# A change to a kernel

A Trainium2 kernel in Tile. Each change is traced through the code before it is run; then its result is given, and at the end why.

## The inputs

From the reference program:

~~~python
D_MODEL = 1024
BATCH = 1
SEQ = 256
DEPTH = 2
HEAD_DIM = 64
ROPE_THETA = 10000.0
NORM_EPS = 1e-6
NEG_INF = -1e30
D_FF = 4 * D_MODEL
Q_BLOCK = 128
MAX_POS_OFFSET = 4096
MLA_HEADS = 8
MLA_Q_RANK = 384
MLA_KV_RANK = 256
MLA_NOPE = 64
MLA_ROPE = 32
MLA_V = 64
DIL_CONFIGS = ((128, 1), (512, 4), (2048, 16))
DIL_GROUPS = len(DIL_CONFIGS)
DIL_HEADS = 4
DIFF_HEADS = 4
DIFF_DIM = 64
MOBA_HEADS = 8
MOBA_BLOCK = 256
MOBA_TOPK = 3
MOBA_Q_CHUNK = 32
N_EVEN = (DEPTH + 1) // 2
N_ODD = DEPTH // 2
EVEN_IN = MLA_Q_RANK + MLA_KV_RANK + MLA_ROPE + 3 * DIL_GROUPS * DIL_HEADS * HEAD_DIM
EVEN_OUT = MLA_HEADS * MLA_V + DIL_HEADS * HEAD_DIM
ODD_IN = 3 * DIFF_HEADS * 2 * DIFF_DIM + 3 * MOBA_HEADS * HEAD_DIM
ODD_OUT = DIFF_HEADS * 2 * DIFF_DIM + MOBA_HEADS * HEAD_DIM
GRID_W = 64
CTX_LEN = 256
N_EVEN_2 = (DEPTH + 1) // 2
N_ODD_2 = DEPTH // 2
C_HYENA = D_MODEL // 2
C_NA = D_MODEL - C_HYENA
NA_HEAD_DIM = 32
NA_HEADS = C_NA // NA_HEAD_DIM
NA_WIN_R = 8
def setup_inputs(seed=0):
    out = dict(first_inputs(seed))
    for name, value in second_inputs(seed + 1).items():
        if name != "x":
            out[name + "_2"] = value
    return out
def setup_inputs(seed=0):
    import zlib
    import numpy as np
    out = dict(_drawn_inputs(seed))
    spreads = {}
    factors = {'mla_q_lat_norm': 3.303,
     'mla_q_norm': 2.969,
     'mla_k_norm': 2.714,
     'dil_q_norm': 4.504,
     'dil_k_norm': 3.349,
     'diff_k_norm': 4.126,
     'moba_q_norm': 3.867,
     'moba_k_norm': 4.651,
     'hy_short_b_2': 2.991,
     'hy_f_freq_2': 4.273,
     'na_rpb_2': 8.479,
     'final_g_2': 8.3,
     'b_router_2': 2.951}
    for name, (base, spread) in spreads.items():
        noise = np.random.default_rng([zlib.crc32(name.encode()), seed]).standard_normal(out[name].shape)
        drawn = base * np.exp(spread * noise) if base else spread * noise
        out[name] = __import__('jax').numpy.asarray(drawn.astype(out[name].dtype))
    for name, factor in factors.items():
        out[name] = (out[name] * factor).astype(out[name].dtype)
    return out
~~~

## The kernel

This version passes the check below. Parts that the changes do not touch are left out, as marked.

~~~python
import math
from contextlib import ExitStack, closing
from functools import partial
from itertools import chain
import numpy as np
import concourse.bass as bass
import concourse.tile as tile
from concourse import mybir
F32 = mybir.dt.float32
F32R = mybir.dt.float32r
BF = mybir.dt.bfloat16
I32 = mybir.dt.int32
# ... lines 13 to 16 left out
D = 1024
# ... lines 18 to 21 left out
SUB = 1024
NE = 8
# ... lines 24 to 34 left out
def packed(w, width, mode):
    out = []
    for m in w:
        K, N = m.shape
        m = m.reshape(K // 128, 128, N)
        for c0 in range(0, N, width):
            c = m[:, :, c0:c0 + width]
            if mode == "k":
                per = 2 * max(1, SUB // c.shape[2])
# ... lines 44 to 47 left out
def packed_ada(w):
    out = []
    for m in w:
        for p in range(6):
            b = m[:, p * D:(p + 1) * D]
            out.append((b if p in (2, 5) else b.T).reshape(4, 2, 128, D).transpose(0, 2, 1, 3).ravel())
# ... lines 54 to 72 left out
    ph = 2 * np.pi * ((n[:, None] * n[None, :]) % 256) / 256
# ... lines 74 to 84 left out
def brow(ap, off, n, parts=128):
    return bass.AP(tensor=ap.tensor, offset=ap.offset + off, ap=[[0, parts], [1, n]])
def dram(ap, off, dims):
    return bass.AP(tensor=ap.tensor, offset=ap.offset + off, ap=dims)
# ... lines 89 to 91 left out
def lagged(*lists):
    out = []
    n = len(lists[0])
    for i in range(n + len(lists) - 1):
        for s, l in enumerate(lists):
# ... lines 97 to 108 left out
class Chunk:
    def __init__(self, key, src, nk, cols, mode):
        self.key, self.src, self.nk, self.cols, self.mode = key, src, nk, cols, mode
        self.raw, self.parts = {}, {}
        if mode == "k":
            self.per = max(1, SUB // cols)
# ... lines 115 to 123 left out
        self.held = False
        self.raw = {}
class Net:
    def __init__(self, ctx, tc, I, C, out, probe=None, stop=None):
        self.ctx, self.tc, self.nc = ctx, tc, tc.nc
        self.I, self.C, self.out = I, C, out
# ... lines 130 to 133 left out
        self.room, self.pools = [], 0
# ... lines 135 to 141 left out
    def order(self, i, name="w"):
        self.tc.stamp_issue_order_token(i.ins, name)
# ... lines 144 to 146 left out
    def setup_stream(self, groups):
        self.seq, self.keys, self.held = [], {}, set()
        for main, side, *late in groups:
# ... lines 150 to 152 left out
            if late:
                late[1] = [it.key for it, _ in m].index(late[1])
                h = len(self.seq) + late[1] + len(s) - late[0]
                self.held |= set(range(h, h + late[0]))
            self.seq += spread(m, s, *late)
        self.pos = 0
# ... lines 159 to 162 left out
    def fetch(self, it, j):
        self.room.append(self.room.pop(0))
        raw = self.room[-1]()
        j0, j1 = j, min(j + 2, it.n)
        if isinstance(it, Ada):
            v = raw.rearrange("p (k c) -> p k c", k=2)
            self.order(self.nc.sync.dma_start(raw, dram(it.src[0], it.src[1] + j * 128 * D, [[2 * SUB, 128], [1, 2 * SUB]])))
# ... lines 170 to 176 left out
            k0, k1, c0, c1 = 0, it.nk, j0 * 128, j1 * 128
            o = 128 * it.nk * c0
        m = (k1 - k0) * (c1 - c0)
        self.order(self.nc.sync.dma_start(raw[:, :m], dram(it.src[0], it.src[1] + o, [[m, 128], [1, m]])))
        v = raw[:, :m].rearrange("p (k c) -> p k c", k=k1 - k0)
        for i in range(j0, j1):
            if it.mode == "k":
                it.raw[i] = v[:, i * it.per - k0:min(k1, (i + 1) * it.per) - k0, :]
            else:
                it.raw[i] = v[:, :, i * 128 - c0:(i + 1) * 128 - c0]
# ... lines 187 to 193 stand in the diff
            self.done += 1
            if j % 2 == 0:
                self.fetch(it, j)
            src = it.raw.pop(j)
            if isinstance(it, Ada):
                self.ada_part(it, j, src)
                continue
            self.flush(AGE)
            _, nk, nc_ = src.shape
            hi = self.ws.tile([128, SUB], F32R, name="whi", tag="whi")
            lo = self.ws.tile([128, SUB], F32R, name="wlo", tag="wlo")
# ... lines 205 to 214 left out
    def w(self, key, kb, c0, n, ahead=None):
# ... lines 216 to 219 left out
        while not (self.seq[self.pos][0] is it and self.seq[self.pos][1] == j):
            self.pos += 1
            assert self.pos < len(self.seq), key
        p = self.pos + 1
# ... lines 224 to 233 left out
    def ada_part(self, it, j, src):
        nc = self.nc
        if not it.row:
            if j == 0:
                it.acc = [self.sm.tile([128, 8], F32, name="msum", tag="msum") for _ in it.runs]
            for r, (vec, (dst, bias, plus)) in enumerate(it.runs):
                acc = it.acc[r]
                out = src if r == len(it.runs) - 1 else self.new_acc()
                self.order(nc.vector.scalar_tensor_tensor(out, src, 1.0, self.crow[vec], op0=ALU.mult, op1=ALU.mult,
                                                          accum_out=acc[:, j:j + 1]))
# ... lines 244 to 254 left out
        if j == 0:
            self.order(nc.scalar.activation(it.acc, src, AF.Copy, scale=c))
# ... lines 257 to 260 left out
        def finish(tiles=None):
            ends = []
            for h in range(2):
                s = slice(h * 512, (h + 1) * 512)
                ps = tiles[h] if tiles else self.ps.tile([128, 512], F32, name="pt", tag="t")
                nc.tensor.matmul(ps, self.ones, it.acc[:, s], start=True, stop=True)
                end = partial(nc.vector.tensor_tensor, out.t[:, s], ps, out.t[:, s], ALU.add)
                if tiles:
                    ends.append(end)
                else:
                    self.order(end())
            return ends
        self.pend.append((self.done, finish, it))
# ... lines 274 to 289 left out
    def scale(self, P, s):
# ... lines 291 to 294 left out
    def rstd(self, dst, ss, n, eps=EPS):
# ... lines 296 to 304 left out
        o(v.tensor_scalar(dst.bitcast(I32), a.bitcast(I32), -0.5, 1597463007.0, op0=ALU.mult, op1=ALU.add))
# ... lines 306 to 326 left out
    def rms(self, x, sq, use, also=None):
        v, o = self.nc.vector, self.order
        ops = []
        for t in range(2):
            ss = self.sm.tile([128, 2], F32, name="ss", tag="ss")
            for hf in range(2):
                o(self.nc.scalar.activation(sq[:, t], x[:, t, hf * 512:(hf + 1) * 512], AF.Square, scale=D ** -0.5,
                                            accum_out=ss[:, hf:hf + 1]))
# ... lines 335 to 337 left out
            ops.append((ss, [w[:, i:i + 1] for i in range(6)]))
        for ss, (a, y, u, b, c, z) in ops:
            o(v.tensor_scalar(a, ss[:, 0:1], ss[:, 1:2], EPS, op0=ALU.add, op1=ALU.add))
            o(v.tensor_scalar(y.bitcast(I32), a.bitcast(I32), -0.5, 1597463007.0, op0=ALU.mult, op1=ALU.add))
# ... lines 342 to 352 left out
    def diag(self, x, tag="xn", bufs=1, keep=None):
        w = self.big.tile([128, D], F32, name="dg", tag=tag, bufs=bufs)
        dg = w[:, 0:256].rearrange("p (a b) -> p a b", a=2)
        sq = w[:, None, 512:].to_broadcast([128, 2, 512])
# ... lines 357 to 360 left out
        self.rms(x, sq, use)
        return dg
    def raw_start(self):
        self.cps = []
        self.raw = (self.big.tile([128, KB, T], F32, name="raw", tag="xn"), self.sm.tile([128, 2, 2], F32, name="ssq", tag="ss"))
    def raw_part(self, x, t, hf):
        nc, (f, ss) = self.nc, self.raw
# ... lines 368 to 372 left out
        self.order(nc.scalar.activation(f, x[:, t, hf * 512:(hf + 1) * 512].rearrange("p (a b) -> p a b", a=4), AF.Square,
                                        scale=D ** -0.5, accum_out=ss[:, t, hf:hf + 1]))
        self.cps.append((f, p))
        for n in {1: 0, 2: 1, 3: 3}.get(2 * t + hf, 0) * [0]:
            self.order(nc.scalar.copy(*self.cps.pop(0)))
    def rstd2(self, ss):
        v, o = self.nc.vector, self.order
        ops = []
        for t in range(2):
            w = self.sm.tile([128, 6], F32, name="rms", tag="rms")
            ops.append([w[:, i:i + 1] for i in range(6)])
        for t, (a, y, u, b, c, z) in enumerate(ops):
            o(v.tensor_scalar(a, ss[:, t, 0:1], ss[:, t, 1:2], EPS, op0=ALU.add, op1=ALU.add))
        for a, y, u, b, c, z in ops:
            o(v.tensor_scalar(y.bitcast(I32), a.bitcast(I32), -0.5, 1597463007.0, op0=ALU.mult, op1=ALU.add))
        for i in range(3):
            for a, y, u, b, c, z in ops:
                m, off, src, dst = ((a, -3.0, y, z), (b, -3.0, z, y), (c, 0.375, y, z))[i]
                o(v.scalar_tensor_tensor(u, m, src, src, op0=ALU.mult, op1=ALU.mult))
            for a, y, u, b, c, z in ops:
                m, off, src, dst = ((a, -3.0, y, z), (b, -3.0, z, y), (c, 0.375, y, z))[i]
                o(v.scalar_tensor_tensor(dst, u, off, src, op0=ALU.add, op1=ALU.mult))
            if i < 2:
                for a, y, u, b, c, z in ops:
                    o(v.tensor_scalar((b, c)[i], a, (0.25, -1.0 / 128)[i], None, op0=ALU.mult))
        return [w[5] for w in ops]
# ... lines 399 to 403 left out
    def normT(self, x, mod, into=None, dg=None, R=None, row=None):
        nc = self.nc
        if into is None:
            raw, ss = self.raw
            f = [raw[:, k] for k in range(KB)]
            hi = self.big.tile([128, KB, T], F32R, name="th", tag="th")
            lo = self.big.tile([128, KB, T], F32R, name="tl", tag="tl")
            with self.tc.high_priority(300):
                ends = []
                if row:
                    p = self.pa.tile([128, 2, 512], F32, name="sc", tag="acc")
                    ends = self.late(row[0], row[1:], "c" if row[0] < 2 else "c2", [p[:, 0], p[:, 1]])
                if R is None:
                    R = self.spread_rows(self.rstd2(ss))
                A, B = mod()
# ... lines 419 to 421 left out
                for k in range(KB):
                    self.order(nc.vector.scalar_tensor_tensor(f[k], f[k], A[:, k:k + 1], R, op0=ALU.mult, op1=ALU.mult))
# ... lines 424 to 431 left out
        with self.tc.high_priority(300):
            dg = dg or self.diag(x)
            A, B = mod()
            for k2 in range(KB // 2):
# ... lines 436 to 440 left out
                f = self.big.tile([128, 2, T], F32, name="hf", tag="hf", bufs=2)
                for k in range(2 * k2, 2 * k2 + 2):
                    self.colsplit(hi[:, k], lo[:, k], p[:, k % 2], A[:, k:k + 1],
                                  B[:, k:k + 1] if B is not None else None, k, f[:, k % 2])
        return hi, lo
    def colsplit(self, hi, lo, p, a, b, i, f=None):
        nc = self.nc
        if f is None:
            f = self.big.tile([128, T], F32, name="hf", tag="hf", bufs=2)
        if b is None:
            self.order(nc.scalar.activation(f, p, AF.Copy, scale=a))
        else:
            self.order(nc.scalar.activation(f, p, AF.Identity, scale=a, bias=b))
# ... lines 454 to 468 left out
    def projT2(self, keys, hT, outs):
        ws = [[self.w(key, k, fb * 128, 128, ahead=0 if i < len(keys) - 1 else 3) for k in range(KB)]
              for i, (key, fb) in enumerate(keys)]
# ... lines 472 to 482 left out
    def out_mm(self, acc, key, hT, kbs, k0, first, last, gate=None):
        kbs = list(kbs)
        if last:
            self.ready(gate[0], (gate[1],), "c" if gate[0] < 2 else "c2")
        def one(t, hf, i, w):
            k = kbs[i]
            j = self.mm3(acc[t][hf],
                         (hT[0][:, k, t * 128:(t + 1) * 128], hT[1][:, k, t * 128:(t + 1) * 128]),
                         w, first and i == 0, last and i == len(kbs) - 1)
            if last and i == len(kbs) - 1:
                self.order(j, "p")
        n = len(kbs)
        m = n - 2 if last else n
# ... lines 496 to 501 left out
        for t in range(2 if last else 0):
# ... lines 503 to 505 left out
    def residual(self, x, acc, key, raw=True):
        gate = self.gate[key]
        if raw:
            self.raw_start()
        with self.tc.high_priority(300):
            for t in range(2):
                for hf in range(2):
                    s = slice(hf * 512, (hf + 1) * 512)
                    m = self.big.tile([128, 512], F32, name="rt", tag="hf", bufs=2)
                    self.order(self.nc.vector.tensor_tensor(m, acc[t][hf], gate[:, s], ALU.mult))
# ... lines 516 to 520 left out
    def headnorm(self, src, nh, d, tmp):
        nc = self.nc
        nc.scalar.activation(tmp, src, AF.Square)
        ss = self.sm.tile([128, 2, nh], F32, name="hss", tag="hss", bufs=2)
        nc.vector.reduce_sum(ss, tmp, axis=AX.X)
        self.rstd(ss, ss, d)
        nc.vector.tensor_tensor(src, src, ss[:, :, :, None].to_broadcast([128, 2, nh, d]), ALU.mult)
    def rope_pool(self, d, rd, name, pool):
        return pool.tile([128, 2, d], F32, name=name + "A"), pool.tile([128, 2, rd], F32, name=name + "B")
    def rope_tables(self, g, d, rd, tabs):
        nc = self.nc
        n = rd // 2
        st = 32 // n
        o = d - rd
        A, Bt = tabs
        for t in range(2):
            cos, sin = self.cos[:, t, ::st], self.sin[:, t, ::st]
            if o:
                self.order(nc.gpsimd.tensor_copy(A[:, t, :o], g[:, :o]))
            for h in range(2):
                gs = g[:, o + h * n:o + (h + 1) * n]
                self.order(nc.gpsimd.tensor_tensor(A[:, t, o + h * n:o + (h + 1) * n], gs, cos, ALU.mult))
# ... lines 543 to 546 left out
        return A, Bt
# ... lines 548 to 553 left out
    def normrope(self, src, nh, d, rd, tabs, sq, rt):
        v = self.nc.vector
        A, Bt = tabs
        n = rd // 2
        o = d - rd
        self.nc.scalar.activation(sq, src, AF.Square)
        ss = self.sm.tile([128, 2, nh], F32, name="hss", tag="hss", bufs=2)
        v.reduce_sum(ss, sq, axis=AX.X)
# ... lines 562 to 566 left out
        v.tensor_tensor(src, src, A[:, :, None, :].to_broadcast([128, 2, nh, d]), ALU.mult)
# ... lines 568 to 571 left out
    def causal_scores(self, units, ph):
        ps = self.pa.tile([128, 2, 512], F32, name="sc", tag="acc")
        for c, a, b in ((0, 0, 0), (128, 1, 0), (256, 1, 1)):
# ... lines 575 to 577 left out
            for u, (q, k) in enumerate(units):
                self.mm(ps[:, u, c:c + 128], q[:, a * 128:a * 128 + 128], k[:, b * 128:b * 128 + 128], a != b, True)
        return ps
    def causal_exp(self, ps, scale, ph, normalise=True, factors=None):
        nc = self.nc
        mx = self.sm.tile([128, 4], F32, name="mx", tag="mx")
        self.order(nc.vector.reduce_max(mx[:, 0:2], ps[:, :, 0:128], axis=AX.X))
        nc.vector.reduce_max(mx[:, 2:4], ps[:, :, 128:384], axis=AX.X)
        if factors:
            m = mx.rearrange("p (a b) -> p a b", a=2)
            nc.vector.tensor_tensor(m, m, factors[1], ALU.mult)
            sc = [[factors[0][:, t, u:u + 1] for t in range(2)] for u in range(2)]
        else:
            nc.vector.tensor_scalar(mx, mx, -scale, None, op0=ALU.mult)
            sc = 2 * [2 * [scale]]
        P = ph.tile([128, 2, 384], F32, name="P", tag="P", bufs=2)
        sm = self.sm.tile([128, 4], F32, name="smx", tag="smx")
        for u in range(2):
            nc.scalar.activation(P[:, u, 0:128], ps[:, u, 0:128], AF.Exp, bias=mx[:, u:u + 1], scale=sc[u][0],
                                 accum_out=sm[:, u:u + 1])
            nc.scalar.activation(P[:, u, 128:384], ps[:, u, 128:384], AF.Exp, bias=mx[:, 2 + u:3 + u], scale=sc[u][1],
                                 accum_out=sm[:, 2 + u:3 + u])
        nc.vector.reciprocal(sm, sm)
        if normalise:
            for u in range(2):
                self.scale(P[:, u, 0:128], sm[:, u:u + 1])
                self.scale(P[:, u, 128:384], sm[:, 2 + u:3 + u])
# ... lines 605 to 612 left out
    def pipe(self, n, stages, order=None):
        st = [None] * n
# ... lines 615 to 620 left out
    def start(self):
        nc, I, C = self.nc, self.I, self.C
        e = self.ctx.enter_context
        self.cn = e(self.tc.tile_pool(name="cn", bufs=1, reuse_waits="tile"))
        self.ws = e(self.tc.tile_pool(name="ws", bufs=1, reuse_waits="tile"))
        self.sm = e(self.tc.tile_pool(name="sm", bufs=4, reuse_waits="tile"))
        self.sm.tile([128, 16], F32, name="even_out", bufs=1)
        self.big = e(self.tc.tile_pool(name="big", bufs=1, reuse_waits="tile"))
# ... lines 629 to 636 left out
        self.new_acc = lambda: ac.tile([128, D], F32, name="acc")
        bufs = {"raw": 5, "whi": 5, "wlo": 5}
        class WS:
            def tile(self, shape, dt, name, tag, bufs=None):
                return ws_tile(shape, dt, name=name, tag=tag, bufs=bufs or WS.b[tag])
            b = bufs
        self.ws = WS()
        self.room = 5 * [lambda: self.ws.tile([128, 2 * SUB], F32, name="raw", tag="raw")]
# ... lines 645 to 648 left out
        self.x = self.big.tile([128, 2, D], F32, name="x", tag="x")
        self.col = {}
        stage = self.big.tile([128, 512], F32, name="stage", tag="hf", bufs=2)
        stage = [stage[:, i * 128:(i + 1) * 128] for i in range(4)]
        def rows(srcs, q):
# ... lines 654 to 656 left out
            for _, ap, k in srcs:
                q.dma_start(t[r:r + k, :], dram(ap, 0, [[128, k], [1, 128]]))
# ... lines 659 to 673 left out
        self.R0 = self.big.tile([128, D], F32, name="R0", tag="gate", bufs=self.gate_bufs)[:, 0:T]
# ... lines 675 to 704 left out
        self.gate = {}
    def late_consts(self):
        nc, I, C = self.nc, self.I, self.C
        cn = self.b1
        g = nc.sync
        mf = self.big.tile([128, 2, D], F32, name="xn", tag="xn")
# ... lines 711 to 733 left out
    def ada_items(self, blk, layer, parts, vec, ctx=False):
        I = self.I
        W = I["ada_w"] if blk == 0 else I["w_ada_2"]
        Bd = I["ada_b"] if blk == 0 else I["b_ada_2"]
        L = blk * 2 + layer
        slot = {0: 0, 1: 1, 3: 2, 4: 3}
        its = []
# ... lines 741 to 752 left out
        its = [it for it in self.keys.values()
               if isinstance(it, Ada) and it.key[1] == L and it.key[2] in parts and it.key[3] == vec]
# ... lines 755 to 757 left out
        its = self.items(L, parts, vec)
# ... lines 759 to 761 left out
    def late(self, L, parts, vec, tiles):
        its = self.items(L, parts, vec)
# ... lines 764 to 767 left out
    def modA(self, L, half, norm):
        self.ready(L, (3 * half, 3 * half + 1), "c" if L < 2 else "c2")
        def get():
            A = self.sm.tile([128, 8], F32, name="mA", tag="mA")
# ... lines 772 to 774 left out
    def row_tile(self, key):
        if key not in self.gate:
            self.gate[key] = self.big.tile([128, D], F32, name="gate", tag="gate", bufs=self.gate_bufs)
# ... lines 778 to 784 left out
class Block1:
# ... lines 786 to 797 left out
    def even(self):
        n, nc = self.n, self.n.nc
        hT = n.normT(n.x, n.modA(0, 0, n.col["nmix"][:, 0:8]), R=n.R0)
        with ExitStack() as es:
# ... lines 802 to 866 left out
            qp = [n.pa.tile([128, 2, 512], F32, name="py", tag="acc") for _ in range(2)]
# ... lines 868 to 875 left out
            kp = [n.pa.tile([128, 2, 512], F32, name="py", tag="acc") for _ in range(2)]
# ... lines 877 to 890 left out
            sq = tmp[:, :, :768].rearrange("p t (h c) -> p t h c", c=96)
# ... lines 892 to 933 left out
            room, oM = {}, []
            def put(j):
                return room[j + 3][:, 3] if j + 3 in room else n.ps.tile([128, 512], F32, name="pg", tag="g")[:, :T]
            def m_o(j, st):
# ... lines 938 to 941 left out
                if not oM:
                    oM.append(n.big.tile([128, 2, 4, T], F32R, name="oM", tag="xn"))
# ... lines 944 to 973 left out
            def d_e(j, st):
                p0, p1 = st
                mx = n.sm.tile([128, 4], F32, name="mxd", tag="mx")[:, 0:2]
# ... lines 977 to 980 left out
                P = att.tile([128, 3, 384], F32, name="Pd", tag="P", bufs=2)
                nc.scalar.activation(P[:, :, 0:128], p0[:, :384].rearrange("p (g c) -> p g c", g=3), AF.Exp,
                                     bias=mx[:, 0:1], scale=0.125, accum_out=sm[:, 0:1])
                nc.scalar.activation(P[:, :, 128:384], p1[:, :3], AF.Exp, bias=mx[:, 1:2], scale=0.125,
                                     accum_out=sm[:, 1:2])
# ... lines 986 to 1025 left out
    def odd(self):
# ... lines 1027 to 1029 left out
        with ExitStack() as es:
# ... lines 1031 to 1042 left out
            for i in range(2):
                nc.vector.scalar_tensor_tensor(lj, lv[:, 2 * i], 1.0, lv[:, 2 * i + 1], op0=ALU.mult, op1=ALU.mult,
                                               accum_out=ls[:, i:i + 1])
# ... lines 1046 to 1131 left out
        acc = n.out_acc()
# ... lines 1133 to 1162 left out
class Block2:
# ... lines 1164 to 1173 left out
        n, nc, I, C = self.n, self.n.nc, self.n.I, self.n.C
# ... lines 1175 to 1203 left out
        n, nc, I, C = self.n, self.n.nc, self.n.I, self.n.C
# ... lines 1205 to 1272 left out
    def context(self):
        n, nc, I = self.n, self.n.nc, self.n.I
# ... lines 1275 to 1278 left out
        nc.gpsimd.dma_start(cx, dram(I["ctx_2"], 0, [[D, 128], [128 * D, 2], [1, D]]))
# ... lines 1280 to 1285 left out
    def even(self):
        n, nc, I, C = self.n, self.n.nc, self.n.I, self.n.C
        g = nc.gpsimd
        mod = n.modA(2, 0, n.col["ng"][:, 0:8])
        with ExitStack() as es:
# ... lines 1291 to 1299 left out
            ks.append(n.big.tile([128, 4, 2 * T], F32R, name="nk1", tag="xn"))
            with n.tc.tile_pool(name="nev", bufs=3, reuse_waits="tile") as ev:
                flat = [[n.dr.tile([512, w], F32R, name="n%s%d" % (nm, i)) for i in range(2)]
                        for nm, w in (("qd", T), ("kd", 2 * T))]
                def put(i, b2, c, p):
# ... lines 1305 to 1309 left out
                    else:
                        nc.scalar.activation(hi, p, AF.Copy, scale=32 ** -0.5)
                        nc.vector.scalar_tensor_tensor(lo, p, 32 ** -0.5, hi.bitcast(F32), op0=ALU.mult, op1=ALU.subtract)
                    for j, a in enumerate((hi, lo)):
                        g.dma_start(dram(d, j * 256 * w + c, [[w, 128], [128 * w, 2], [1, T]]), a)
                ws = []
                for src, c in ((hc, T), (hT, 0)):
                    for j2 in range(0, 4, 2):
                        p = n.ps.tile([128, 2, T], F32, name="pg", tag="g")
                        for f in range(2):
                            if src is hc:
                                ws.append([n.w(("win", 4), k, (j2 + f) * 128, 128, ahead=0) for k in range(KB)])
# ... lines 1322 to 1329 left out
            def qk(b):
                if b == 2:
                    ks.append(n.big.tile([128, 4, 2 * T], F32R, name="nk2", tag="tl"))
                st = qs[b % 3], ks[b % 3]
                for i, parts in enumerate(((0, 0, 1, 1), (0, 1, 0, 1))):
                    d, w = flat[i][b // 2], flat[i][b // 2].shape[1]
                    for r, j in enumerate(parts):
                        g.dma_start(st[i][32 * r:32 * r + 32],
                                    dram(d, (j * 256 + b % 2 * 128) * w, [[w, 32], [32 * w, 4], [1, w]]))
                return st
            pv = [n.pa.tile([128, 2, 512], F32, name="py", tag="acc") for _ in range(2)]
            for k in range(KB):
                w = n.w(("win", 5), k, 0, 512)
                for s, src in enumerate((hT, hc)):
# ... lines 1344 to 1352 left out
            srow = n.big.tile([128, 512], F32, name="srow", tag="hf", bufs=2)[0:48, 0:128]
            g.dma_start(srow[0:36], dram(I["hy_short_w_2"], 0, [[128, 36], [1, 128]]))
            g.dma_start(srow[36:48], dram(I["hy_short_b_2"], 0, [[128, 12], [1, 128]]))
# ... lines 1356 to 1361 left out
            def conv(b, _):
# ... lines 1363 to 1366 left out
                nc.scalar.activation(o, p[:, :T], AF.Identity, scale=sw[:, 1, b:b + 1], bias=sw[:, 3, b:b + 1])
# ... lines 1368 to 1380 left out
            na = n.big.tile([128, 2, 4, T], F32R, name="na", tag="th")
# ... lines 1382 to 1387 left out
            g.dma_start(self.fwd, dram(C["hy_fwd"], 0, [[512, 128], [128 * 512, 2], [1, 512]]))
            g.dma_start(self.inv, dram(C["hy_inv"], 0, [[512, 128], [128 * 512, 2], [1, 512]]))
# ... lines 1390 to 1402 left out
            oa = n.big.tile([128, 2, 4, T], F32R, name="oa", tag="tl")
            oh, ol = oa[:, 0], oa[:, 1]
            for j in range(4):
# ... lines 1406 to 1409 left out
                f = n.big.tile([128, T], F32, name="hf", tag="hf", bufs=2)
# ... lines 1411 to 1422 left out
    def bias_rows(self):
        n, nc, I, C = self.n, self.n.nc, self.n.I, self.n.C
        self.biasd = n.dr.tile([128, NH * 219], F32, name="biasd")
        with ExitStack() as es:
# ... lines 1427 to 1429 left out
            for h in range(0, NH, 8):
                rev = rp.tile([128, 8, 219], F32, name="rev", bufs=1)
                raw = rp.tile([128, 8 * 219], F32, name="raw8", bufs=1)
                for r in range(2):
                    nc.sync.dma_start(rev[64 * r:64 * r + 64],
                                      dram(I["na_rpb_2"], (5 - r) * 31 + 15 - 63 + 465 * h, [[1, 64], [465, 8], [1, 219]]))
# ... lines 1436 to 1442 left out
    def neighborhood(self, qks, qk, v, nh, nl):
        n, nc, I, C = self.n, self.n.nc, self.n.I, self.n.C
        with ExitStack() as es:
            ph = es.enter_context(n.tc.tile_pool(name="nb", bufs=1, reuse_waits="tile"))
            mf = n.big.tile([128, T], F32, name="hf", tag="hf", bufs=2)
            nc.gpsimd.dma_start(mf, C["na_mask"])
            mask = ph.tile([128, T], BF, name="nmask")
            nc.vector.tensor_copy(mask, mf)
            raw = {}
            qks.append(qk(2))
            def scores(h, _):
                b = h // 4
                if h % 4 == 0:
                    if b == 1:
                        qks.append(qk(3))
# ... lines 1458 to 1460 left out
                for i, t in enumerate((1, 0)):
                    n.mm(s[:, i], qks[b][0][:, h % 4, t * 128:(t + 1) * 128], qks[b][1][:, h % 4], True, False)
                    n.mm(s[:, i, :T], n.eyeb, mask, False, True)
                return s
            sums = []
            def soft(h, s):
# ... lines 1467 to 1470 left out
                mx = n.sm.tile([128, 4], F32, name="mx2", tag="mx")[:, 0:2]
                sm = n.sm.tile([128, 4], F32, name="sm2", tag="smx")[:, 0:2]
                n.order(nc.vector.reduce_max(mx, s, axis=AX.X), "s")
# ... lines 1474 to 1476 left out
                n.order(nc.vector.tensor_scalar(mx, mx, -1.0, None, op0=ALU.mult), "s")
                P = ph.tile([128, 2, 512], F32, name="nP", bufs=2)
                for i in range(2):
                    nc.scalar.activation(P[:, i], s[:, i], AF.Exp, bias=mx[:, i:i + 1], accum_out=sm[:, i:i + 1])
                return P, sm
            def turn(h, st):
# ... lines 1483 to 1488 left out
                for k2 in range(2):
                    p = n.ps.tile([128, 2, T], F32, name="pt", tag="t")
                    for k in range(2):
                        for i, t in enumerate((1, 0)):
# ... lines 1493 to 1508 left out
    def ffn_items(self):
        n = self.n
        up = []
        for i in range(11):
            up.append([Chunk(("f%d" % k, i), (n.I["ffn_w%d_2" % k], i * 256 * D), KB, 256, "c") for k in (1, 3)])
        down = [Chunk(("f2", i), (n.I["ffn_w2_2"], i * 256 * D), 2, D, "k") for i in range(11)]
        return lagged(up, down)
    def ffn(self):
# ... lines 1517 to 1520 left out
        acc = n.out_acc()
        with ExitStack() as es:
            ph = es.enter_context(n.tc.tile_pool(name="ffn", bufs=2, reuse_waits="tile"))
            def up(i, _):
# ... lines 1525 to 1529 left out
                if i == 0:
                    n.projT2([(("f1", i), f) for f in range(2)], hT, [p[:, 0] for p in ps])
                    for f, p in enumerate(ps):
# ... lines 1533 to 1551 left out
    def fourier(self):
# ... lines 1553 to 1555 left out
        with ExitStack() as es:
            ph = es.enter_context(n.tc.tile_pool(name="four", bufs=1, reuse_waits="tile"))
            fd = ph.tile([128, 2, 512], F32, name="fd")
            g.dma_start(fd, dram(C["fft"], 0, [[512, 128], [128 * 512, 2], [1, 512]]))
# ... lines 1560 to 1573 left out
            oh = n.big.tile([128, KB, T], F32R, name="th", tag="th")
            ol = n.big.tile([128, KB, T], F32R, name="tl", tag="tl")
# ... lines 1576 to 1590 left out
    def moe_items(self):
        up, down = [], []
        for i in range(NE * 7):
            e, c = i // 7, i % 7
            up.append([Chunk(("e%d" % k, i), self.expert_src(k, e, c), KB, 512, "k") for k in (1, 3)])
            down.append(Chunk(("e2", i), self.expert_src(2, e, c), 4, D, "k"))
        return lagged(up, [[]] * len(up), down)
    def route_setup(self):
        n, nc, I, C = self.n, self.n.nc, self.n.I, self.n.C
# ... lines 1600 to 1603 left out
        g.dma_start(wr, dram(I["w_router_2"], 0, [[NE, 128], [128 * NE, KB], [1, NE]]))
        self.lbias = rp.tile([128, NE], F32, name="br")
        g.dma_start(self.lbias, brow(I["b_router_2"], 0, NE))
        self.low = rp.tile([128, NE, NE], F32, name="low")
        g.dma_start(self.low.rearrange("p a b -> p (a b)"), brow(C["lower8"], 0, 64))
        self.bef = rp.tile([128, 128], F32, name="bef")
        g.dma_start(self.bef, C["before"])
        A, Bs = self.moe_mod = n.modA(3, 1, n.col["ng"][:, 24:32])()
        self.wra = rp.tile([128, KB, NE], F32, name="wra")
        v.tensor_tensor(self.wra, wr, A[:, :, None].to_broadcast([128, KB, NE]), ALU.mult)
        v.tensor_tensor(wr, wr, Bs[:, :, None].to_broadcast([128, KB, NE]), ALU.mult)
# ... lines 1615 to 1618 left out
    def route(self, gate, mask, pos, over):
        n, nc, rp = self.n, self.n.nc, self.rp
        v = nc.vector
        xT = n.big.tile([128, KB, T], F32, name="tl", tag="tl")
# ... lines 1623 to 1626 left out
        def turn(t, hf):
# ... lines 1628 to 1632 left out
            turned.append((t, hf))
# ... lines 1634 to 1644 left out
        sq = n.big.tile([128, 2, 512], F32, name="rsq", tag="xn")
        n.rms(n.x, sq, use, turn)
        p = n.pa.tile([128, 2, 512], F32, name="sc", tag="acc")
        ends = n.late(3, (5,), "c2", [p[:, 0], p[:, 1]])
# ... lines 1649 to 1657 left out
        n.order(v.reduce_sum(rank, gt, axis=AX.X))
        n.order(v.tensor_scalar(mask, rank, 2.0, None, op0=ALU.is_lt))
        pp = n.ps.tile([128, 2, NE], F32, name="pt", tag="t")
        n.mm(pp[:, 0], self.bef, mask[:, 0], True, True)
        n.mm(pp[:, 1], n.ones, mask[:, 0], True, False)
        n.mm(pp[:, 1], self.bef, mask[:, 1], False, True)
        for t in range(2):
            v.tensor_scalar(self.scaled[:, t], mask[:, t], rs[:, t:t + 1], None, op0=ALU.mult)
        for e in ends:
            n.order(e())
        v.tensor_copy(pos, pp)
        def rest():
            mx = n.sm.tile([128, 4], F32, name="mx2", tag="mx")[:, 0:2]
            sm = n.sm.tile([128, 4], F32, name="sm2", tag="smx")[:, 0:2]
            v.reduce_max(mx, lg, axis=AX.X)
            v.tensor_scalar(mx, mx, -1.0, None, op0=ALU.mult)
            for t in range(2):
                nc.scalar.activation(gate[:, t], lg[:, t], AF.Exp, bias=mx[:, t:t + 1])
            v.tensor_tensor(gate, gate, mask, ALU.mult)
            v.reduce_sum(sm, gate, axis=AX.X)
            v.reciprocal(sm, sm)
            v.tensor_tensor(gate, gate, sm[:, :, None].to_broadcast([128, 2, NE]), ALU.mult)
            pp = n.ps.tile([128, NE], F32, name="pt", tag="t")
            n.mm(pp, n.ones, mask[:, 0], True, False)
            n.mm(pp, n.ones, mask[:, 1], False, True)
# ... lines 1683 to 1685 left out
            v.tensor_copy(over, most)
        return rest
    def slot_maps(self, e, base, pos, mask, slots, ph, name="mPT"):
        n, v = self.n, self.n.nc.vector
        P = ph.tile([128, 2, 128], F32, name="mP")
        Q = ph.tile([128, 2, 128], F32, name="mQ")
        for t in range(2):
            m = n.sm.tile([128, 1], F32, name="ps1")
            v.tensor_scalar(m, pos[:, t, e:e + 1], -float(base), None, op0=ALU.add)
            v.tensor_scalar(Q[:, t], slots, m, self.scaled[:, t, e:e + 1], op0=ALU.is_equal, op1=ALU.mult)
            v.tensor_scalar(P[:, t], slots, m, mask[:, t, e:e + 1], op0=ALU.is_equal, op1=ALU.mult)
# ... lines 1697 to 1703 left out
    def moe(self):
        n, nc, I, C = self.n, self.n.nc, self.n.I, self.n.C
        n.widen(1, AT1)
        with ExitStack() as es:
            ph = es.enter_context(n.tc.tile_pool(name="moe", bufs=1, reuse_waits="tile"))
            gate = ph.tile([128, 2, NE], F32, name="mgate")
            mask = ph.tile([128, 2, NE], F32, name="mmask")
            pos = ph.tile([128, 2, NE], F32, name="mpos")
            self.scaled = ph.tile([128, 2, NE], F32, name="mscaled")
            over = ph.tile([128, 1], I32, name="mover")
            slots = ph.tile([128, 128], F32, name="mslots")
            ph.tile([128, 56], F32, name="even_out")
            nc.gpsimd.iota(slots, pattern=[[1, 128]], base=0, channel_multiplier=0, allow_small_or_imprecise_dtypes=True)
            rest = self.route(gate, mask, pos, over)
            A, Bs = self.moe_mod
            wk = es.enter_context(n.tc.tile_pool(name="mwk", bufs=2, reuse_waits="tile"))
            acc = n.big.tile([128, 2, D], F32, name="macc", tag="xn")
            nc.gpsimd.memset(acc, 0.0)
            xe, ye, PT = {}, {}, {}
            def gather(e):
                if e % 2:
                    xs = wk.tile([128, 2, KB, 128], F32R, name="xo", bufs=1)
                else:
                    xs = n.big.tile([128, 2, KB, 128], F32R, name="th", tag="th")
                Q, PT[e], turn = self.slot_maps(e, 0, pos, mask, slots, ph)
                for k4 in range(2):
                    p = n.ps.tile([128, 4, 128], F32, name="pt", tag="t")
                    f = n.big.tile([128, 4, 128], F32, name="hf", tag="hf", bufs=2)
# ... lines 1732 to 1734 left out
                    for k in range(4):
                        j = 4 * k4 + k
                        nc.scalar.activation(f[:, k], p[:, k], AF.Identity, scale=A[:, j:j + 1], bias=Bs[:, j:j + 1])
# ... lines 1738 to 1742 left out
            def up(i, _):
# ... lines 1744 to 1747 left out
                for j, nm in enumerate(("e1", "e3")):
                    for k in range(KB):
                        n.mm3(p[:, j], (xe[e][0][:, k], xe[e][1][:, k]), n.w((nm, i), k, 0, 512), k == 0, k == KB - 1)
                s = wk.tile([128, 512], F32, name="ms", bufs=1)
                g = wk.tile([128, 512], F32, name="mg")
# ... lines 1753 to 1755 left out
            def turn(i, g):
                p = n.ps.tile([128, 4, 128], F32, name="pt", tag="t")
                for f in range(4):
                    n.tp(p[:, f], g[:, f * 128:(f + 1) * 128])
                gg = n.big.tile([128, 2, 4, 128], F32R, name="gg", tag="gate", bufs=n.gate_bufs)
                gh, gl = gg[:, 0], gg[:, 1]
                n.split(gh, gl, p)
                return gh, gl
            def down(i, st):
                e, c = i // 7, i % 7
                if c == 0:
                    ye[e] = [n.ps.tile([128, 512], F32, name="pg", tag="g") for _ in range(2)]
# ... lines 1768 to 1785 stand in the diff
                        y = ye[e][hf]
                        if e == NE - 1:
                            y = n.big.tile([128, 512], F32, name="hf", tag="hf", bufs=2)
                            nc.vector.tensor_tensor(y, ye[e][hf], gt[:, hf * 512:(hf + 1) * 512], ALU.mult)
                        n.split(yh[:, hf], yl[:, hf], y)
                    ye[e] = yh, yl
                return None
            gt = n.gate[3, 5]
            def add(e, t, hf, p):
                a = acc[:, t, hf * 512:(hf + 1) * 512]
                nc.vector.scalar_tensor_tensor(a, p, gate[:, t, e:e + 1], a, op0=ALU.mult, op1=ALU.add)
            def late(e, t, hf, p):
                a = acc[:, t, hf * 512:(hf + 1) * 512]
                m = wk.tile([128, 512], F32, name="ms", bufs=1)
                nc.vector.scalar_tensor_tensor(m, p, gate[:, t, e:e + 1], gt[:, hf * 512:(hf + 1) * 512],
                                               op0=ALU.mult, op1=ALU.mult)
                nc.vector.tensor_tensor(a, a, m, ALU.add)
            def back(i, _):
                e, c = i // 7, i % 7
                if c < 6:
                    return
                for hf in range(2):
                    for t in range(2):
                        p = n.ps.tile([128, 512], F32, name="pt", tag="t")
                        q = PT[e][:, t]
                        n.mm(p, q, ye[e][0][:, hf], True, False)
                        n.mm(p, q, ye[e][1][:, hf], False, True)
                        add(e, t, hf, p)
                if e == NE - 2:
# ... lines 1815 to 1820 stand in the diff
            n.acs.close()
# ... lines 1822 to 1832 stand in the diff
        with n.tc.If(rv > 0):
            for e in range(NE):
                Q, Pt, turn = self.slot_maps(e, 128, pos, mask, slots, ph, "oPT")
                turn()
                x = wk.tile([128, KB, 128], F32, name="xo", bufs=1)
                for k4 in range(2):
                    p = n.ps.tile([128, 4, 128], F32, name="pt", tag="t")
                    for k in range(4):
                        j = 4 * k4 + k
                        for t in range(2):
                            n.mm(p[:, k], n.x[:, t, j * 128:(j + 1) * 128], Q[:, t], t == 0, t == 1)
                    for k in range(4):
                        j = 4 * k4 + k
                        nc.scalar.activation(x[:, j], p[:, k], AF.Identity, scale=A[:, j:j + 1], bias=Bs[:, j:j + 1])
                y = n.pa.tile([128, 2, 512], F32, name="sc", tag="acc")
                y = [y[:, hf] for hf in range(2)]
                for c in range(7):
                    p = n.pa.tile([128, 2, 512], F32, name="sc", tag="acc")
                    for j, nm in enumerate((1, 3)):
                        for k4 in range(2):
                            w = n.ws.tile([128, 2 * SUB], F32, name="raw", tag="raw")
                            ap, o = self.expert_src(nm, e, c)
                            nc.sync.dma_start(w, dram(ap, o + k4 * 256 * D, [[2048, 128], [1, 2048]]))
# ... lines 1856 to 1858 left out
                    s = wk.tile([128, 512], F32, name="ms", bufs=1)
                    g = wk.tile([128, 512], F32, name="mg")
# ... lines 1861 to 1865 left out
                    gT = wk.tile([128, 4, 128], F32, name="ms", bufs=1)
                    n.cp(gT, p)
                    for f2 in range(2):
                        w = n.ws.tile([128, 2 * SUB], F32, name="raw", tag="raw")
                        ap, o = self.expert_src(2, e, c)
                        nc.sync.dma_start(w, dram(ap, o + f2 * 256 * D, [[2048, 128], [1, 2048]]))
# ... lines 1872 to 1876 left out
                ys = [n.big.tile([128, 512], F32, name="hf", tag="hf", bufs=2) for _ in range(2)]
                for hf in range(2):
                    n.cp(ys[hf], y[hf])
                for t in range(2):
                    for hf in range(2):
                        p = n.ps.tile([128, 512], F32, name="pt", tag="t")
                        n.mm(p, Pt[:, t].bitcast(F32), ys[hf])
                        add(e, t, hf, p)
    def finish(self, x, fg):
        n, nc = self.n, self.n.nc
        n.probe("x8", x)
        xn = n.big.tile([128, 2, D], F32, name="xn", tag="th")
# ... lines 1889 to 1902 stand in the diff
    net.start()
    b1, b2 = Block1(net), Block2(net)
    def side(k):
        return [it for b, l, ps in SIDE[k] for it in net.ada_items(b, l, ps, "c2" if b else "c", (b, l) == (1, 0) and 0 in ps)]
    steps = [
        (b1.even, lambda: b1.even_items(), side(0), 24, ("eout", 0)),
        (lambda: b1.mlp(0), lambda: b1.mlp_items(0), side(1)),
        (b1.odd, b1.odd_items, side(2)),
        (lambda: b1.mlp(1), lambda: b1.mlp_items(1), side(3)),
        (b2.even, b2.even_items, side(4)),
# ... lines 1913 to 1924 left out
        for hf in range(2):
            net.raw_part(net.x, t, hf)
    R = net.spread_rows(net.rstd2(net.raw[1]))
# ... lines 1928 to 1935 left out
    for i, (run, *_) in enumerate(steps):
# ... lines 1937 to 1952 left out
def spread(main, side, late=0, at=0):
    out, k = [], 0
    early = len(side) - late
    n = at if late else int(len(main) * .75)
    for i, m in enumerate(main):
        if late and i == at:
            out += side[k:]
            k = len(side)
        out.append(m)
        while k < early and k * n <= (i - 3) * early:
            out.append(side[k])
            k += 1
    return out + side[k:]
def _kernel_names():
    return ["x", "c", "positions", "ada_w", "ada_b", "norm_mix", "norm_mlp", "mlp_w1", "mlp_w2", "even_w_in",
# ... lines 1968 to 1972 left out
            "w_fourier_2", "w_router_2", "b_router_2", "moe_w1_2", "moe_w3_2", "moe_w2_2", "final_g_2"]
def kernel(**inputs):
# ... lines 1975 to 1978 left out
    arrays, I, C = {}, {}, {}
    for group, given in ((I, {k: inputs[k] for k in _kernel_names()}), (C, constants())):
        pre = "in_" if group is I else "const_"
        for k, a in given.items():
# ... lines 1983 to 1985 left out
            elif k == "w_in_2":
                a = np.concatenate([packed(a[:, :, i * 512:(i + 1) * 512], 512, "k" if i == 5 else "c") for i in range(6)])
            elif k in PACK:
# ... lines 1989 to 1997 left out
~~~

## The check

Each version is built for the chip and then run in the instruction-level simulator with its race detector on. The run must end, and the outputs must be finite and agree with the reference within bounds. A version can fail by a data race, a semaphore race, a deadlock, NaN or inf, wrong values, a read of memory that it has not written, or a refusal by the build. The simulator fills memory that was never written with NaN and refuses most reads of bytes that still belong to an earlier tile. Tile gives a tile its slot at its first write; tiles of one tag take their slots in the order in which the code first writes them, while other ready work may be reordered; a deadlock over slots is found when the kernel is built. The race detector takes semaphore waits and drains, with what follows from them, as order. Queue order serves between TensorE's matmuls and transposes, except in the row-tile case below; on another engine it does not order a compute instruction's write after an earlier compute instruction's read, whatever the distance. It also counts as data races, when nothing orders them, two engines on one PSUM bank and 32-partition quadrant, reads included; two matmuls from different row tiles of one tiling mode into one bank and quadrant; and two Pool instructions in which different Q7 cores both read or both write the same 16 partitions, the cores being counted from each operand's start partition. A wait on an engine's compute instruction covers its earlier compute instructions. Most reads of SBUF or PSUM bytes last written under another tensor's name are refused, padding included.

## Change 1, to the kernel above

~~~diff
--- before.py
+++ after.py
@@ -187,7 +187,8 @@
     def widen(self, n, at=0, side="left"):
         pool = self.ctx.enter_context(self.tc.tile_pool(name="raw%d" % self.pools, bufs=n, side=side, reuse_waits="tile"))
         self.pools += 1
-        self.room[at:at] = n * [lambda: pool.tile([128, 2 * SUB], F32, name="rawm")]
+        self.spare = lambda: pool.tile([128, 2 * SUB], F32, name="rawm")
+        self.room[at:at] = n * [self.spare]
     def pump(self, upto):
         while self.done < min(upto, len(self.seq)):
             it, j = self.seq[self.done]
@@ -1768,18 +1769,26 @@
                 def part(f, hf, w):
                     n.mm3(ye[e][hf], (st[0][:, f], st[1][:, f]), w, c == 0 and f == 0, c == 6 and f == 3)
                 last = i == 7 * NE - 1
+                if last:
+                    fg = n.spare()[:, :D]
+                    nc.gpsimd.dma_start(fg, brow(I["final_g_2"], 0, D))
+                    fgs.extend(fg[:, hf * 512:(hf + 1) * 512] for hf in range(2))
                 m = 2 if last else 4
                 with n.tc.high_priority(3000) if last else ExitStack():
                     for f in range(m):
                         for hf in range(2):
                             part(f, hf, n.w(("e2", i), f, hf * 512, 512))
+                        if last and f == 0:
+                            nc.gpsimd.tensor_copy(st[0][0:1, 0, 0:1], over[0:1, 0:1])
+                            flag = n.sm.tile([128, 4], I32, name="mflag", tag="mx")
+                            nc.gpsimd.tensor_copy(flag[0:1, 0:1], st[0][0:1, 0, 0:1].bitcast(F32))
                     ws = [[n.w(("e2", i), f, hf * 512, 512) for hf in range(2)] for f in range(m, 4)]
                     for hf in range(2):
                         for f in range(m, 4):
                             part(f, hf, ws[f - m][hf])
                 if c == 6:
                     if e == NE - 1:
-                        self.overflow(A, Bs, pos, mask, gate, slots, over, acc, wk, ph, late)
+                        self.overflow(A, Bs, pos, mask, gate, slots, flag, acc, wk, ph, late)
                     yy = n.big.tile([128, 2, 2, 512], F32R, name="tl", tag="tl")
                     yh, yl = yy[:, 0], yy[:, 1]
                     for hf in range(2):
@@ -1815,6 +1824,7 @@
                     for t in range(2):
                         nc.vector.tensor_tensor(acc[:, t], acc[:, t], gt, ALU.mult)
                         nc.gpsimd.tensor_tensor(acc[:, t], acc[:, t], n.x[:, t], ALU.add)
+            fgs = []
             gather(0)
             rest()
             self.rxs.close()
@@ -1822,11 +1832,7 @@
             n.widen(NR, AT2, "right")
             n.probe("gate", gate)
             drain(n.pipe(NE * 7, [up, turn, down, back], (0, 2, 1, 3)))
-            fg = []
-            for hf in range(2):
-                fg.append(wk.tile([128, 512], F32, name="mg"))
-                nc.gpsimd.dma_start(fg[hf], brow(I["final_g_2"], hf * 512, 512))
-            self.finish(acc, fg)
+            self.finish(acc, fgs)
     def overflow(self, A, Bs, pos, mask, gate, slots, over, acc, wk, ph, add):
         n, nc = self.n, self.n.nc
         rv = nc.values_load(over[0:1, 0:1], min_val=0, max_val=1)
@@ -1889,14 +1895,23 @@
         ss = n.sm.tile([128, 2, 2], F32, name="ssq", tag="ss")
         for hf in range(2):
             for t in range(2):
-                n.order(nc.scalar.activation(xn[:, t, 0:512], x[:, t, hf * 512:(hf + 1) * 512], AF.Square, scale=D ** -0.5,
-                                             accum_out=ss[:, t, hf:hf + 1]))
-        for t, r in enumerate(n.rstd2(ss)):
-            for hf in range(2):
+                v = x[:, t, hf * 512:(hf + 1) * 512]
+                sq = n.big.tile([128, 512], F32, name="hf", tag="hf", bufs=2)
+                n.order(nc.scalar.activation(sq, v, AF.Square, scale=D ** -0.5, accum_out=ss[:, t, hf:hf + 1]))
+                if (t, hf) != (1, 1):
+                    n.order(nc.gpsimd.tensor_tensor(xn[:, t, hf * 512:(hf + 1) * 512], v, fg[hf], ALU.mult))
+        r = n.rstd2(ss)
+        for hf in range(2):
+            for t in range(2):
                 s = slice(hf * 512, (hf + 1) * 512)
-                nc.vector.scalar_tensor_tensor(xn[:, t, s], x[:, t, s], r, fg[hf], op0=ALU.mult, op1=ALU.mult)
-                (nc.scalar if hf else nc.sync).dma_start(
-                    dram(n.out, t * 128 * D + hf * 512, [[D, 128], [1, 512]]), xn[:, t, s])
+                o = xn[:, t, s]
+                if (t, hf) == (1, 1):
+                    n.order(nc.vector.scalar_tensor_tensor(o, x[:, t, s], r[t], fg[hf], op0=ALU.mult, op1=ALU.mult))
+                elif hf:
+                    n.order(nc.vector.tensor_scalar(o, o, r[t], None, op0=ALU.mult))
+                else:
+                    n.order(nc.scalar.activation(o, o, AF.Copy, scale=r[t]))
+                (nc.scalar if hf else nc.sync).dma_start(dram(n.out, t * 128 * D + hf * 512, [[D, 128], [1, 512]]), o)
 def build(ctx, tc, I, C, out, probe=None, upto=99):
     net = Net(ctx, tc, I, C, out, probe)
     net.gate_bufs = 2
~~~

### Trace

1. Hunks in order.
 - `widen`: stores its allocator as `self.spare`; `room` receives the same callable n times. Pool `raw%d`, name "rawm", [128, 2048] F32.
 - `down`, when `last`: one `n.spare()` tile is taken, its first 1024 columns are filled by a gpsimd DMA of `final_g_2`, and two halves go into `fgs`.
 - `down`, after f = 0: two Pool copies, `over` to one element of `st[0]`, then that element to `flag`, a new [128, 4] I32 tile in tag "mx" of `sm`.
 - The `overflow` call receives `flag` in place of `over`.
 - `fgs = []` is set before `gather(0)`; the two "mg" tiles with their DMAs after the pipe are gone; `finish` receives `fgs`.
 - `finish`: squares go to "hf" tiles, three quarters are premultiplied by g on Pool into `xn`, and the final scaling is split over ScalarE and VectorE.

2. Which pool does `n.spare` name at the last `down`? `moe` calls `n.widen(1, AT1)`, then `n.widen(NR, AT2, "right")` before `drain(n.pipe(...))`. Each `widen` call has its own local `pool`, so the lambda does not rebind, and `spare` is that of the second call. That pool is entered into `self.ctx`, not into `es`, so it outlives `moe`. It is open when `finish` reads.

3. Can the spare tile starve the weight stream? `last` is i = 55, and the e2 chunk of i = 55 is the final entry of `moe_items`: 4 row blocks, 1024 columns, `per` = max(1, 1024 // 1024) = 1. It therefore has 4 parts and two fetches, at j = 0 and j = 2. At most those two fetches can follow the spare in code order. `fetch` rotates `room`, which holds at least five `ws` entries, the one from `AT1` and NR more, so two consecutive fetches take two different entries of the ring. For a fetch to wait on the spare's slot, all the other slots of this pool must be held and none of them come free. The value of NR and the read-ahead of `w` are left out. Two trailing fetches on neighbouring entries reach the spare's slot only if NR is very small and the stream has hardly run ahead. The printed lines show no such cycle.

4. Does the spare write over live data? It gets its slot at its first write, the DMA, which waits for the release of the tile before it. That tile's readers are the splits in `pump`, and none of those depends on `fg`. Columns 0 to 1023 are all written by `brow(I["final_g_2"], 0, D)`, whose dims are [0, 128] and [1, 1024]. The slices hf = 0 and 1 cover 0–511 and 512–1023. Columns 1024 to 2047 are never read.

5. Names in the closures. `down` reads `fgs`, assigned in `moe` before any pipe stage runs. `I` comes from `n, nc, I, C = ...` in `moe`. `fg` and `flag` are locals of `down`. `flag` is used under `c == 6` and `e == NE - 1`, which is i = 55, exactly where `last` assigned it at f = 0. No unbound name is reached.

6. Shapes and types of the flag chain. `turn` returns `gh = gg[:, 0]`, shape [128, 4, 128], so `st[0][0:1, 0, 0:1]` is [1, 1], like `over[0:1, 0:1]`. The first copy casts I32 to F32R, the second reads through `.bitcast(F32)` and casts to I32. `values_load` bounds the value to 0 or 1, and both survive fp32 exactly. All operands are SBUF, so the Trainium skill's ban on GpSimd touching PSUM does not bite.

7. Does the first copy destroy an operand still in use? It overwrites row 0, column 0 of the f = 0 block of the high part. With m = 2 the loop runs f = 0 with hf = 0 and 1, both emitted before the `if last and f == 0` lines. Then f = 1 follows, and later `range(m, 4)` gives 2 and 3. `part` indexes `st[0][:, f]`, so no later matmul reads block 0. The write after PE's reads is a dependency on one tile that Tile orders with a semaphore. High priority may move instructions, but not across that dependency.

8. The two Pool copies are neighbours: the second reads what the first wrote. The Trainium skill warns that consecutive Pool instructions do not synchronise different Q7 cores. Here both touch partition 0 only, which belongs to core 0 in source and destination, and the access is also a tracked write-then-read. No two cores share the 16 partitions.

9. `flag` is read by `values_load(over[0:1, 0:1])` in `overflow`, where the parameter is now `flag`. Those four bytes are exactly those that the second copy wrote under the name "mflag". The tag "mx" already holds [128, 4] four-byte tiles, so its size is unchanged. The printed lines of the `If` body allocate nothing from "mx". Could the branch wait on something behind it? Flag waits for the f = 0 matmuls, which are earlier in code and do not depend on the branch.

10. `finish`, first loop, order (hf, t) = (0,0), (0,1), (1,0), (1,1). Each trip takes an "hf" tile of 512 F32, 2 KiB, the size that `stage` already has. Four tiles pass through two slots; each is written by Square and read by nobody, so it releases at once. `accum_out` fills all four columns of `ss` before `rstd2` reads them.

11. Pool premultiplies (t, hf) = (0,0), (1,0), (0,1): `xn` = x · g, all F32 SBUF starting at partition 0, [128, 512] each. The (1,1) quarter is skipped. Does every quarter of `xn` have a writer before it is read? Second loop: (0,0) and (1,0) go to ScalarE in place, (0,1) to VectorE `tensor_scalar` in place, and (1,1) to `scalar_tensor_tensor` from `x`, r[1] and g. The three in-place ones are exactly the three premultiplied, and the fourth does not read `xn`. None gets g or r twice.

12. Are the scale operands right? `rstd2` returns `[w[5] for w in ops]`, one [128, 1] AP per t, and `r[t]` indexes it. `AF.Copy` with an AP scale is the form `colsplit` uses, and the skill allows a per-partition scale. Full aliasing of input and output is element for element, with no shifted overlap, so VectorE's two-port mode does no harm.

13. Order between engines: Pool write to ScalarE or VectorE in-place, then DMA out. Each crosses engines on the same tile region, so Tile supplies the wait. Output offsets t·128·D + hf·512 are disjoint over the four stores. `n.order` stamps follow code order, which agrees with the data flow.

14. Removed block: the "mg" tiles and their DMAs go, and their only consumers were in `finish`. "mg" keeps its slots for `up`. The "th" slot for `xn` was last taken by the gather of e = 6 (e = 7 takes "xo"), long finished.

15. Weighing. No certain fault was found. The riskiest new access is the Pool write into `st[0]` while matmuls of the same tile are in flight; it is closed by `part(f, hf, ...)` never returning to f = 0 and by the tile dependency. The remaining doubt is the spare's slot with NR unseen, which would show as a deadlock at build. The forecast is that the version passes.

Verdict before the run: it passes the check (chance of passing: 83 in 100).

### Result

The version passed the check. It also gave the right result on a Trainium2 chip.

## Why change 1 passed

A near version deadlocked:

~~~text
DeadlockException: Deadlock detected!
Tile mg_20306 (needed by I-20236, BassTileConditionalBlock from kernel.py::1837) is waiting for a slot of tag 'mg' (without tag= or offset=, a tile's tag is its name) of pool 'mwk' (bufs=2); all of that tag's slots are held by mg_20193, mg_20195.
If the tiles on a line above must be live at the same time, raise bufs= for their tag or give some of them another tag.
  line 2006, in kernel: with _tile.TileContext(nc) as tc:
~~~

From that version to this one:

~~~diff
--- before.py
+++ after.py
@@ -188,5 +188,6 @@
         pool = self.ctx.enter_context(self.tc.tile_pool(name="raw%d" % self.pools, bufs=n, side=side, reuse_waits="tile"))
         self.pools += 1
-        self.room[at:at] = n * [lambda: pool.tile([128, 2 * SUB], F32, name="rawm")]
+        self.spare = lambda: pool.tile([128, 2 * SUB], F32, name="rawm")
+        self.room[at:at] = n * [self.spare]
     def pump(self, upto):
         while self.done < min(upto, len(self.seq)):
@@ -1770,7 +1771,7 @@
                 last = i == 7 * NE - 1
                 if last:
-                    for hf in range(2):
-                        fg.append(wk.tile([128, 512], F32, name="mg"))
-                        nc.gpsimd.dma_start(fg[hf], brow(I["final_g_2"], hf * 512, 512))
+                    fg = n.spare()[:, :D]
+                    nc.gpsimd.dma_start(fg, brow(I["final_g_2"], 0, D))
+                    fgs.extend(fg[:, hf * 512:(hf + 1) * 512] for hf in range(2))
                 m = 2 if last else 4
                 with n.tc.high_priority(3000) if last else ExitStack():
@@ -1779,6 +1780,7 @@
                             part(f, hf, n.w(("e2", i), f, hf * 512, 512))
                         if last and f == 0:
-                            flag = st[0].bitcast(I32)[0:1, 0, 0:1]
-                            nc.gpsimd.tensor_copy(flag, over[0:1, 0:1])
+                            nc.gpsimd.tensor_copy(st[0][0:1, 0, 0:1], over[0:1, 0:1])
+                            flag = n.sm.tile([128, 4], I32, name="mflag", tag="mx")
+                            nc.gpsimd.tensor_copy(flag[0:1, 0:1], st[0][0:1, 0, 0:1].bitcast(F32))
                     ws = [[n.w(("e2", i), f, hf * 512, 512) for hf in range(2)] for f in range(m, 4)]
                     for hf in range(2):
@@ -1823,5 +1825,5 @@
                         nc.vector.tensor_tensor(acc[:, t], acc[:, t], gt, ALU.mult)
                         nc.gpsimd.tensor_tensor(acc[:, t], acc[:, t], n.x[:, t], ALU.add)
-            fg = []
+            fgs = []
             gather(0)
             rest()
@@ -1831,5 +1833,5 @@
             n.probe("gate", gate)
             drain(n.pipe(NE * 7, [up, turn, down, back], (0, 2, 1, 3)))
-            self.finish(acc, fg)
+            self.finish(acc, fgs)
     def overflow(self, A, Bs, pos, mask, gate, slots, over, acc, wk, ph, add):
         n, nc = self.n, self.n.nc
~~~

The easiest place to break was where `final_g_2` is held. `down` now loads it when `last` is true, and later in the same call runs `self.overflow(...)`, whose `If` body takes `g = wk.tile([128, 512], F32, name="mg")`. `finish` reads the gain only after the pipe, hence after that block.

The line that keeps this right is `fg = n.spare()[:, :D]`: a "rawm" tile of the pool from the last `widen`, a pool from which the printed body of `overflow` takes nothing. Its own weights come from tag "raw" of `n.ws`.

The near version wrote `fg.append(wk.tile([128, 512], F32, name="mg"))` twice at the same place. Its message names pool `mwk`, `bufs=2`, slots held by `mg_20193` and `mg_20195`, and the waiter `mg_20306`, needed by a `BassTileConditionalBlock`. The holders are the two gain halves: tiles of one tag are first written in code order, so both have their slots before the block asks for one, and only `finish` ends their life. The block cannot get a slot until `finish`, and `finish` comes after the block. The rule is in the message: all slots of a tag held means waiting. The order comes from the code.

The kernel before the change also used "mg", but allocated it after `drain(...)`, when the block was already past.

The trace in hindsight. The deciding point is only half reached. Step 2 establishes that the spare belongs to a pool that outlives `moe`, step 3 finds no wait on its slot in the printed lines, and step 14 notes that the "mg" tiles go. But step 14 counts those slots only "for `up`" and leaves out the "mg" tile in the `If` body, the claimant that deadlocked in the near version; step 9 searched that body only for tag "mx". Step 3 rested on the left-out `NR`, on the left-out read-ahead of `w`, and on a count of `room` that unseen `widen` calls could alter. The pass settles its doubt about starving the weight stream for this build.

To carry over. When a load is moved ahead of a conditional block and its tile is read after the block, check every tag that the block allocates against the slots that the moved tile holds.
